# MLA attention loop reordered to run scores two query blocks ahead, and the two RWKV low-rank up-projections stacked on the two partition halves

A Trainium2 kernel in raw Bass, reviewed for correctness before it was run.

## The reference

~~~python
import jax, jax.numpy as jnp
from jax import lax
import numpy as np
D_MODEL = 1024
BATCH = 1
SEQ = 1024
DEPTH = 1
CHUNK = 64
Q_BLOCK = 128
EPS = 1e-6
NEG_INF = -1e30
MLA_HEADS = 4
MLA_NOPE = 128
MLA_ROPE = 64
MLA_V = 128
Q_LORA = 256
KV_LORA = 128
ROPE_THETA = 10000.0
RWKV_HEADS = 8
RWKV_HD = 64
RWKV_W = RWKV_HEADS * RWKV_HD
DECAY_LORA = 64
AAA_LORA = 64
GATE_LORA = 128
LNX_EPS = 64e-5
MLA_OUT = MLA_HEADS * MLA_V
MIX_W = MLA_OUT + RWKV_W
MLA_IN = Q_LORA + KV_LORA + MLA_ROPE
RWKV_IN = 3 * RWKV_W + DECAY_LORA + AAA_LORA + GATE_LORA
IN_COLS = MLA_IN + RWKV_IN
MEM_TOKENS = 256
XA_HEADS = 4
XA_HD = D_MODEL // XA_HEADS
PEER_HEADS = 8
N_KEYS = 128
N_EXPERTS = N_KEYS * N_KEYS
PEER_TOPK = 16
PEER_QDIM = 256
PEER_HALF = PEER_QDIM // 2
TOKEN_BLOCK = 128
kernel_name = "hybrid_mla_rwkv7_peer_block"
def _rmsnorm(x, g):
    xf = x.astype(jnp.float32)
    y = xf * lax.rsqrt(jnp.mean(xf * xf, axis=-1, keepdims=True) + EPS)
    return (y * g.astype(jnp.float32)).astype(x.dtype)
def _split(p, sizes):
    return jnp.split(p, np.cumsum(sizes)[:-1].tolist(), axis=-1)
def _rope(t, positions):
    d = t.shape[-1]
    inv = ROPE_THETA ** (-jnp.arange(0, d, 2, dtype=jnp.float32) / d)
    ang = positions.astype(jnp.float32)[..., None] * inv
    cos, sin = jnp.cos(ang)[:, :, None, :], jnp.sin(ang)[:, :, None, :]
    tf = t.astype(jnp.float32)
    t1, t2 = tf[..., : d // 2], tf[..., d // 2:]
    return jnp.concatenate([t1 * cos - t2 * sin, t1 * sin + t2 * cos], axis=-1).astype(t.dtype)
def _mla_group(p, positions, q_norm_g, kv_norm_g, w_uq, w_ukv):
    B, S, _ = p.shape
    c_q, c_kv, k_r = _split(p, [Q_LORA, KV_LORA, MLA_ROPE])
    q = (_rmsnorm(c_q, q_norm_g) @ w_uq).reshape(B, S, MLA_HEADS, MLA_NOPE + MLA_ROPE)
    kv = (_rmsnorm(c_kv, kv_norm_g) @ w_ukv).reshape(B, S, MLA_HEADS, MLA_NOPE + MLA_V)
    q_nope, q_rope = q[..., :MLA_NOPE], _rope(q[..., MLA_NOPE:], positions)
    k_nope, v = kv[..., :MLA_NOPE], kv[..., MLA_NOPE:]
    k_rope = jnp.broadcast_to(_rope(k_r[:, :, None, :], positions), (B, S, MLA_HEADS, MLA_ROPE))
    q = jnp.concatenate([q_nope, q_rope], axis=-1)
    k = jnp.concatenate([k_nope, k_rope], axis=-1)
    scale = (MLA_NOPE + MLA_ROPE) ** -0.5
    chunk_id = jnp.arange(S) // CHUNK
    outs = []
    for i in range(S // Q_BLOCK):
        s0, s1 = i * Q_BLOCK, (i + 1) * Q_BLOCK
        sc = jnp.einsum('bqhd,bkhd->bhqk', q[:, s0:s1], k[:, :s1],
                        preferred_element_type=jnp.float32) * scale
        mask = chunk_id[s0:s1, None] >= chunk_id[None, :s1]
        sc = jnp.where(mask[None, None], sc, NEG_INF)
        pr = jax.nn.softmax(sc, axis=-1).astype(v.dtype)
        outs.append(jnp.einsum('bhqk,bkhd->bqhd', pr, v[:, :s1]))
    return jnp.concatenate(outs, axis=1).reshape(B, S, MLA_OUT)
def _rwkv_scan(r, w, k, v, kk, a):
    B, S, H, N = r.shape
    def step(state, inp):
        r_t, w_t, k_t, v_t, kk_t, a_t = inp
        sa = jnp.einsum('bhvk,bhk->bhv', state, kk_t)
        state = (state * w_t[:, :, None, :]
                 - sa[..., None] * (kk_t * a_t)[:, :, None, :]
                 + v_t[..., None] * k_t[:, :, None, :])
        return state, jnp.einsum('bhvk,bhk->bhv', state, r_t)
    xs = tuple(jnp.moveaxis(t, 1, 0) for t in (r, w, k, v, kk, a))
    _, ys = lax.scan(step, jnp.zeros((B, H, N, N), jnp.float32), xs)
    return jnp.moveaxis(ys, 0, 1)
def _rwkv7_group(p, shift_mu, w0, w_up, a0, a_up, g_up, k_k, k_a, r_k, lnx_w, lnx_b):
    B, S, _ = p.shape
    f32 = jnp.float32
    p_prev = jnp.pad(p[:, :-1], ((0, 0), (1, 0), (0, 0)))
    p = p + (p_prev - p) * shift_mu
    r, k, v, wd, ad, gd = _split(p, [RWKV_W, RWKV_W, RWKV_W, DECAY_LORA, AAA_LORA, GATE_LORA])
    r, k, v = r.astype(f32), k.astype(f32), v.astype(f32)
    w_pre = (w0 + jnp.tanh(wd) @ w_up).astype(f32)
    decay = jnp.exp(-jnp.exp(-jax.nn.softplus(-w_pre) - 0.5))
    a = jax.nn.sigmoid((a0 + ad @ a_up).astype(f32))
    g = (jax.nn.sigmoid(gd) @ g_up).astype(f32)
    hs = lambda t: t.reshape(B, S, RWKV_HEADS, RWKV_HD)
    kk = hs(k * k_k.astype(f32))
    kk = kk / jnp.maximum(jnp.linalg.norm(kk, axis=-1, keepdims=True), 1e-12)
    k = k * (1.0 + (a - 1.0) * k_a.astype(f32))
    r, k, v, decay, a = hs(r), hs(k), hs(v), hs(decay), hs(a)
    y = _rwkv_scan(r, decay, k, v, kk, a)
    mu = jnp.mean(y, axis=-1, keepdims=True)
    var = jnp.mean(jnp.square(y - mu), axis=-1, keepdims=True)
    y = ((y - mu) * lax.rsqrt(var + LNX_EPS)).reshape(B, S, RWKV_W)
    y = y * lnx_w.astype(f32) + lnx_b.astype(f32)
    bonus = jnp.sum(r * k * r_k.astype(f32), axis=-1, keepdims=True) * v
    y = (y + bonus.reshape(B, S, RWKV_W)) * g
    return y.astype(p.dtype)
def _cross_attention(hn, memn, wq, wk, wv, wo):
    B, S, _ = hn.shape
    M = memn.shape[1]
    q = (hn @ wq).reshape(B, S, XA_HEADS, XA_HD)
    km = (memn @ wk).reshape(B, M, XA_HEADS, XA_HD)
    vm = (memn @ wv).reshape(B, M, XA_HEADS, XA_HD)
    sc = jnp.einsum('bqhd,bmhd->bhqm', q, km, preferred_element_type=jnp.float32) * XA_HD ** -0.5
    pr = jax.nn.softmax(sc, axis=-1).astype(vm.dtype)
    o = jnp.einsum('bhqm,bmhd->bqhd', pr, vm).reshape(B, S, D_MODEL)
    return o @ wo
def _peer(hn, w_query, sub_keys, expert_u, expert_v):
    B, S, D = hn.shape
    q = (hn @ w_query).reshape(B, S, PEER_HEADS, 2, PEER_HALF)
    s = jnp.einsum('bshpd,hpkd->bshpk', q, sub_keys, preferred_element_type=jnp.float32)
    v1, i1 = lax.top_k(s[..., 0, :], PEER_TOPK)
    v2, i2 = lax.top_k(s[..., 1, :], PEER_TOPK)
    cand = (v1[..., :, None] + v2[..., None, :]).reshape(B, S, PEER_HEADS, PEER_TOPK * PEER_TOPK)
    cv, ci = lax.top_k(cand, PEER_TOPK)
    e1 = jnp.take_along_axis(i1, ci // PEER_TOPK, axis=-1)
    e2 = jnp.take_along_axis(i2, ci % PEER_TOPK, axis=-1)
    expert = e1 * N_KEYS + e2
    gate = jax.nn.softmax(cv, axis=-1)
    T = B * S
    nb = T // TOKEN_BLOCK
    HK = PEER_HEADS * PEER_TOPK
    xb = hn.reshape(nb, TOKEN_BLOCK, D)
    ib = expert.reshape(nb, TOKEN_BLOCK, HK)
    gb = gate.reshape(nb, TOKEN_BLOCK, HK)
    def block(args):
        xt, it, gt = args
        u = expert_u[it]
        pre = jnp.einsum('tkd,td->tk', u, xt, preferred_element_type=jnp.float32)
        act = (jax.nn.gelu(pre, approximate=False) * gt).astype(xt.dtype)
        return jnp.einsum('tk,tkd->td', act, expert_v[it])
    return lax.map(block, (xb, ib, gb)).reshape(B, S, D)
def setup_inputs(seed: int = 0) -> dict:
    key = jax.random.key(seed)
    ks = iter(jax.random.split(key, 64))
    f32 = jnp.float32
    L = DEPTH
    def nrm(shape, scale):
        return jax.random.normal(next(ks), shape, f32) * scale
    def gain(shape):
        return 1.0 + nrm(shape, 0.02)
    x = nrm((BATCH, SEQ, D_MODEL), 1.0)
    mem = nrm((BATCH, MEM_TOKENS, D_MODEL), 1.0)
    offsets = jax.random.randint(next(ks), (BATCH, 1), 0, 4096, dtype=jnp.int32)
    positions = offsets + jnp.arange(SEQ, dtype=jnp.int32)[None, :]
    return {
        "x": x,
        "mem": mem,
        "positions": positions,
        "norm_mix_g": gain((L, D_MODEL)),
        "w_in": nrm((L, D_MODEL, IN_COLS), D_MODEL ** -0.5),
        "shift_mu": jax.random.uniform(next(ks), (L, RWKV_IN), f32),
        "q_norm_g": gain((L, Q_LORA)),
        "kv_norm_g": gain((L, KV_LORA)),
        "w_uq": nrm((L, Q_LORA, MLA_HEADS * (MLA_NOPE + MLA_ROPE)), Q_LORA ** -0.5),
        "w_ukv": nrm((L, KV_LORA, MLA_HEADS * (MLA_NOPE + MLA_V)), KV_LORA ** -0.5),
        "rw_w0": nrm((L, RWKV_W), 1.0),
        "rw_w_up": nrm((L, DECAY_LORA, RWKV_W), DECAY_LORA ** -0.5),
        "rw_a0": nrm((L, RWKV_W), 0.5),
        "rw_a_up": nrm((L, AAA_LORA, RWKV_W), AAA_LORA ** -0.5),
        "rw_g_up": nrm((L, GATE_LORA, RWKV_W), GATE_LORA ** -0.5),
        "rw_k_k": 0.85 + nrm((L, RWKV_W), 0.05),
        "rw_k_a": 1.0 + nrm((L, RWKV_W), 0.05),
        "rw_r_k": nrm((L, RWKV_HEADS, RWKV_HD), 0.1),
        "rw_lnx_w": gain((L, RWKV_W)),
        "rw_lnx_b": nrm((L, RWKV_W), 0.02),
        "w_out": nrm((L, MIX_W, D_MODEL), MIX_W ** -0.5),
        "norm_xa_g": gain((L, D_MODEL)),
        "norm_mem_g": gain((L, D_MODEL)),
        "xa_wq": nrm((L, D_MODEL, D_MODEL), D_MODEL ** -0.5),
        "xa_wk": nrm((L, D_MODEL, D_MODEL), D_MODEL ** -0.5),
        "xa_wv": nrm((L, D_MODEL, D_MODEL), D_MODEL ** -0.5),
        "xa_wo": nrm((L, D_MODEL, D_MODEL), D_MODEL ** -0.5),
        "norm_ffn_g": gain((L, D_MODEL)),
        "peer_wq": nrm((L, D_MODEL, PEER_HEADS * PEER_QDIM), D_MODEL ** -0.5),
        "peer_keys": nrm((L, PEER_HEADS, 2, N_KEYS, PEER_HALF), PEER_HALF ** -0.5),
        "expert_u": nrm((L, N_EXPERTS, D_MODEL), D_MODEL ** -0.5),
        "expert_v": nrm((L, N_EXPERTS, D_MODEL), 0.05),
        "final_norm_g": gain((D_MODEL,)),
    }
def reference(x, mem, positions, norm_mix_g, w_in, shift_mu, q_norm_g, kv_norm_g, w_uq, w_ukv,
              rw_w0, rw_w_up, rw_a0, rw_a_up, rw_g_up, rw_k_k, rw_k_a, rw_r_k, rw_lnx_w, rw_lnx_b,
              w_out, norm_xa_g, norm_mem_g, xa_wq, xa_wk, xa_wv, xa_wo,
              norm_ffn_g, peer_wq, peer_keys, expert_u, expert_v, final_norm_g):
    h = x
    for l in range(DEPTH):
        hn = _rmsnorm(h, norm_mix_g[l])
        p = hn @ w_in[l]
        p_mla, p_rwkv = p[..., :MLA_IN], p[..., MLA_IN:]
        y_mla = _mla_group(p_mla, positions, q_norm_g[l], kv_norm_g[l], w_uq[l], w_ukv[l])
        y_rwkv = _rwkv7_group(p_rwkv, shift_mu[l], rw_w0[l], rw_w_up[l], rw_a0[l], rw_a_up[l],
                              rw_g_up[l], rw_k_k[l], rw_k_a[l], rw_r_k[l], rw_lnx_w[l], rw_lnx_b[l])
        h = h + jnp.concatenate([y_mla, y_rwkv], axis=-1) @ w_out[l]
        hn = _rmsnorm(h, norm_xa_g[l])
        memn = _rmsnorm(mem, norm_mem_g[l])
        h = h + _cross_attention(hn, memn, xa_wq[l], xa_wk[l], xa_wv[l], xa_wo[l])
        hn = _rmsnorm(h, norm_ffn_g[l])
        h = h + _peer(hn, peer_wq[l], peer_keys[l], expert_u[l], expert_v[l])
    return _rmsnorm(h, final_norm_g)
_drawn_inputs = setup_inputs
def setup_inputs(seed=0):
    import zlib
    import numpy as np
    out = dict(_drawn_inputs(seed))
    spreads = {}
    factors = {'norm_mix_g': 4.177,
     'q_norm_g': 8.0,
     'kv_norm_g': 8.0,
     'rw_k_k': 32.295,
     'rw_k_a': 2.755,
     'rw_lnx_w': 23.355,
     'rw_lnx_b': 27.335,
     'norm_xa_g': 8.0,
     'norm_mem_g': 8.0,
     'norm_ffn_g': 64.0,
     'expert_u': 2.783,
     'final_norm_g': 7.502}
    for name, (base, spread) in spreads.items():
        noise = np.random.default_rng([zlib.crc32(name.encode()), seed]).standard_normal(out[name].shape)
        drawn = base * np.exp(spread * noise) if base else spread * noise
        out[name] = __import__('jax').numpy.asarray(drawn.astype(out[name].dtype))
    for name, factor in factors.items():
        out[name] = (out[name] * factor).astype(out[name].dtype)
    return out
~~~

## The kernel before

This version passed the check below.

Parts that the change does not touch are left out, as marked.

~~~python
from contextlib import ExitStack
import concourse.bass as bass
import numpy as np
from concourse import mybir
F32 = mybir.dt.float32
F32R = mybir.dt.float32r
I32 = mybir.dt.int32
U32 = mybir.dt.uint32
ALU = mybir.AluOpType
ACT = mybir.ActivationFunctionType
AX = mybir.AxisListType
P = 128
D = 1024
T = 1024
KC = D // P
NT = T // P
HALF = 512
EPS = 1e-6
MLA_HEADS = 4
ROPE = 64
Q_LORA = 256
KV_LORA = 128
RW = 512
PAIRS = 4
CH = 64
LNX_EPS = 64e-5
MEM = 256
XH = 4
PH = 8
NK = 128
TOPK = 16
CQ, CKV, RT, KT, VT, GT, KRWD, AD, NF = 0, 2, 3, 7, 11, 15, 16, 17, 18
COLS = {}
# ... lines 34 to 39 left out
NCOLS = _at
class Stage:
# ... lines 42 to 51 left out
    def sb(self, name, shape, dt=F32):
        return self.stack.enter_context(self.nc.sbuf_tensor(f"{self.name}_{name}", shape, dt))
    def psum(self, name, shape, dt=F32):
        return self.stack.enter_context(self.nc.psum_tensor(f"{self.name}_{name}", shape, dt))
    def sem(self, name):
        self.sems.append(self.nc.alloc_semaphore(f"{self.name}_{name}"))
        return self.sems[-1]
    def block(self):
        return self.stack.enter_context(self.nc.Block())
def col(consts, name, i=0, rows=P):
    c = COLS[name] + i
    return consts["cols"][0:rows, c:c + 1]
# ... lines 64 to 66 left out
TWO_PI = 2.0 * np.pi
TWO_PI_A = 6.28125
TWO_PI_B = float(np.float32(round((TWO_PI - TWO_PI_A) * 2 ** 21) / 2 ** 21))
TWO_PI_C = float(TWO_PI - TWO_PI_A - TWO_PI_B)
ROUNDER = 12582912.0
PI_BELOW = 3.1415925
# ... lines 73 to 88 left out
def build_constants(nc, consts, cols_d, x_d, xT, x_sums, weights, first_raw, positions, ang, sin):
    with Stage(nc, "const") as st:
# ... lines 91 to 98 left out
        def _(sp):
            sp.dma_start(consts["cols"][:, :], cols_d).then_inc(loaded, 16)
            sp.dma_start(pos_i[:, :], positions.broadcast_to([ROPE, T])).then_inc(pos_loaded, 16)
            for kc in range(KC):
                sp.dma_start(xT[:, kc, :], x_d[kc]).then_inc(x_loaded[kc], 16)
            sp.dma_start(first_raw[:, :], weights[0]).then_inc(raw_loaded, 16)
            sp.wait_ge(loaded, 16)
            sp.wait_ge(raw_loaded, 16)
        @block.scalar
# ... lines 108 to 125 left out
        def _(dve):
            dve.wait_ge(pos_loaded, 16)
            nc.vector.tensor_copy(ang[:, :], pos_i[:, :])
            dve.wait_ge(loaded, 16)
            dve.drain()
            nc.vector.tensor_scalar(ang[:, :], ang[:, :], col(consts, "inv", 0, ROPE), None, ALU.mult)
# ... lines 132 to 203 left out
class SplitInput:
    def __init__(self, nc, st, consts, src, gain=None, rstd=None, summed=None):
# ... lines 206 to 209 left out
        if gain:
# ... lines 211 to 215 left out
            self.std_ready, self.rstd_ready = st.sem("std_ready"), st.sem("rstd_ready")
    def highs(self, act, loaded=None):
        if loaded is not None:
            act.wait_ge(loaded, 16)
        for kc in range(KC):
            if self.gain:
# ... lines 222 to 258 left out
class Projection:
# ... lines 260 to 339 left out
    def products(self, pe, after=None):
# ... lines 341 to 366 left out
        self.pairs(pe, 1, self.n // 2, pair)
def project_in_stage(nc, consts, xT, x_sums, rstd, weights, first_raw, following, feats_d, feats):
    with Stage(nc, "pin") as st:
        x = SplitInput(nc, st, consts, xT, "mix", rstd, x_sums)
# ... lines 371 to 378 left out
        def _(sp):
# ... lines 380 to 385 left out
            for i, n in enumerate((NF // 2, NF // 2 - 1)):
                sp.wait_ge(stored[i], 16 * n)
            sp.dma_start(feats[:, :, :], feats_d[0:3].rearrange("f p t -> p f t")).then_inc(feats_loaded, 16)
            proj.load_following(sp)
            sp.wait_ge(feats_loaded, 16)
            for i in range(2):
                sp.wait_ge(shift_done, NF - 1 + i)
                sp.dma_start(feats_d[NF - 2 + i], shifted[i][:, :]).then_inc(stored[i], 16)
                sp.wait_ge(stored[i], 16 * (NF // 2 + 1))
        @block.tensor
# ... lines 396 to 402 left out
        def _(dve):
# ... lines 404 to 420 left out
            proj.takes(dve, take)
def mla_prepare_stage(nc, consts, feats, feats_d, ang, cos, sin, krope, wq, wkv, w_q, w_kv):
    with Stage(nc, "mprep") as st:
        sq = st.sb("sq", [P, 3, T])
# ... lines 425 to 437 left out
        def _(sp):
            sp.dma_start(kr[:, :], feats_d[KRWD, 0:64]).then_inc(loaded, 16)
            sp.dma_start(wq[:, :, :], w_q[0]).then_inc(w_loaded, 16)
            sp.dma_start(wkv[:, :], w_kv[0]).then_inc(w_loaded, 16)
            sp.wait_ge(w_loaded, 32)
        @block.scalar
        def _(act):
# ... lines 445 to 454 left out
        def _(pe):
# ... lines 456 to 462 left out
            last.then_inc(sums_ready, 1)
            pe.wait_ge(loaded, 16)
            for h in range(2):
                last = nc.tensor.matmul(rot_ps[:, h, :], consts["rot"][:, :], kr[:, h * HALF:(h + 1) * HALF],
# ... lines 467 to 476 left out
        def _(dve):
# ... lines 478 to 481 left out
            for w in range(2):
                part = slice(w * NT, (w + 1) * NT)
                nc.vector.tensor_tensor(diag[:, part, :], consts["ident"][:, :].unsqueeze(1).broadcast_to([P, NT, P]),
                                        std[:, part].unsqueeze(2).broadcast_to([P, NT, P]), ALU.mult
# ... lines 486 to 491 left out
            nc.vector.tensor_tensor(krope[:, :], krope[:, :], krot[:, :], ALU.add)
            for f, (gain, i) in enumerate((("qg", 0), ("qg", 1), ("kvg", 0))):
                dve.wait_ge(spread_ready, f // 2 + 1)
                nc.vector.scalar_tensor_tensor(out=feats[:, f, :], in0=feats[:, f, :], scalar=col(consts, gain, i),
                                               in1=spread[:, 2 * (f // 2):2 * (f // 2) + 2, :].rearrange(
                                                   "p a t -> p (a t)"), op0=ALU.mult, op1=ALU.mult)
def mla_stage(nc, consts, feats, cos, sin, krope, mix, wq, wkv, w_q, w_kv, gates_d):
# ... lines 499 to 503 left out
    with Stage(nc, "mla") as st:
# ... lines 505 to 536 left out
        def _(pe):
            def scores(h, i):
                pe.wait_ge(x_taken, h * takes + (1 + (3 if i == 0 else 3 + i)))
                dst = x[(i + 1) % 2]
# ... lines 541 to 563 left out
            with pe.Fori(0, MLA_HEADS) as h:
# ... lines 565 to 579 left out
                for a in range(2):
                    last = nc.tensor.matmul(x[0][:, a, :], consts["rot"][:, :], qraw[:, a * HALF:(a + 1) * HALF],
                                            start=True, stop=True)
                last.then_inc(x_full, 1)
                pe.wait_ge(x_taken, h * takes + 3)
                for a in range(2):
                    last = nc.tensor.matmul(x[1][:, a, :], wkv[:, 0:P], feats[:, CKV, a * HALF:(a + 1) * HALF],
                                            start=True, stop=True)
                last.then_inc(x_full, 1)
                pe.wait_ge(rope_done, h + 2)
                for i in range(NT):
                    last = nc.tensor.matmul(x[0][:, i // 4, (i % 4) * P:(i % 4 + 1) * P],
                                            feats[:, CKV, i * P:(i + 1) * P], wkv[:, P:2 * P], start=True, stop=True)
                last.then_inc(x_full, 1)
                scores(h, 0)
                for i in range(NT):
                    if i + 1 < NT:
                        scores(h, i + 1)
                    transposes(h, i)
                    weigh(h, i)
        @block.scalar
        def _(act):
            def exps(h, i):
                act.wait_ge(max_ready, h * NT + (i + 1))
                nc.scalar.activation(pr[i % 2][:, 0:keys(i)],
                                     x[(i + 1) % 2][:, :, :].rearrange("p a b -> p (a b)")[:, 0:keys(i)], ACT.Exp,
                                     bias=mx[:, i % 2:i % 2 + 1], scale=scale,
                                     accum_out=rsum[:, i % 2:i % 2 + 1]).then_inc(x_taken, 1)
            nc.scalar.activation(rsum[:, 0:1], consts["ones"][:, 0:1], ACT.Copy).then_inc(x_taken, 1)
            nc.scalar.activation(rsum[:, 1:2], consts["ones"][:, 0:1], ACT.Copy).then_inc(pt_taken, 2)
            with act.Fori(0, MLA_HEADS) as h:
                act.wait_ge(x_full, h * fills + 1)
                act.wait_ge(rope_done, h + 1)
                nc.scalar.activation(qraw[:, :], x[0][0:ROPE, :, :].rearrange("p a b -> p (a b)"),
                                     ACT.Copy).then_inc(x_taken, 1)
                act.wait_ge(x_full, h * fills + 2)
                nc.scalar.activation(qn[:, :], x[1][:, :, :].rearrange("p a b -> p (a b)"),
                                     ACT.Copy).then_inc(x_taken, 1)
                act.wait_ge(x_full, h * fills + 4)
                nc.scalar.activation(kn[:, :], x[1][:, :, :].rearrange("p a b -> p (a b)"),
                                     ACT.Copy).then_inc(x_taken, 1)
                act.wait_ge(x_full, h * fills + 5)
                act.wait_ge(po_taken, h * NT + 2)
                nc.scalar.activation(v[:, :, :].rearrange("p a b -> p (a b)"),
                                     x[0][:, :, :].rearrange("p a b -> p (a b)"), ACT.Copy).then_inc(x_taken, 1)
                exps(h, 0)
                for i in range(NT):
                    for g in range(groups[i]):
                        n = before[i] + g
                        if i >= 2 and g == 0:
                            act.wait_ge(po_full, h * NT + (i - 1))
                        act.wait_ge(pt_full, h * before[NT] + (n + 1))
                        m = min(4, i + 1 - 4 * g)
                        nc.scalar.activation(prT[i % 2][:, 4 * g:4 * g + m, :], pt[n % 2][:, 0:m, :],
                                             ACT.Copy).then_inc(pt_taken, 1)
                    if i + 1 < NT:
                        exps(h, i + 1)
        @block.vector
        def _(dve):
            def maxima(h, i):
                dve.wait_ge(x_full, h * fills + (6 + i))
                s = x[(i + 1) % 2][:, :, :].rearrange("p a b -> p (a b)")
                nc.vector.memset(s[0:64, keys(i) - 64:keys(i)], -1e30)
                dve.drain()
                nc.vector.tensor_reduce(mx[:, i % 2:i % 2 + 1], s[:, 0:keys(i)], AX.X, ALU.max)
                dve.drain()
                nc.vector.tensor_scalar(mx[:, i % 2:i % 2 + 1], mx[:, i % 2:i % 2 + 1], -scale, None,
                                        ALU.mult).then_inc(max_ready, 1)
            def normalise(h, i):
                dve.wait_ge(x_taken, h * takes + (1 + 4 + i + 1))
                nc.vector.reciprocal(rsum[:, i % 2:i % 2 + 1], rsum[:, i % 2:i % 2 + 1])
                dve.drain()
                nc.vector.tensor_scalar(pr[i % 2][:, 0:keys(i)], pr[i % 2][:, 0:keys(i)], rsum[:, i % 2:i % 2 + 1],
                                        None, ALU.mult).then_inc(probs_ready, 1)
            def output(h, i):
                dve.wait_ge(po_full, h * NT + (i + 1))
                nc.vector.tensor_copy(mix[:, bass.ds(h, 1), i * P:(i + 1) * P].rearrange("p a t -> p (a t)"),
                                      po[i % 2][:, 0:P]).then_inc(po_taken, 1)
            nc.vector.memset(mx[:, 0:1], 0.0).then_inc(rope_done, 1)
            nc.vector.memset(mx[:, 1:2], 0.0).then_inc(po_taken, 2)
            dve.drain()
            with dve.Fori(0, MLA_HEADS) as h:
                dve.wait_ge(x_taken, h * takes + 2)
                nc.vector.tensor_tensor(qr[:, :], qraw[:, :], cos[:, :], ALU.mult)
                dve.wait_ge(x_full, h * fills + 3)
                nc.vector.tensor_tensor(qrot[:, :], x[0][0:ROPE, :, :].rearrange("p a b -> p (a b)"), sin[:, :],
                                        ALU.mult)
                dve.drain()
                nc.vector.tensor_tensor(qr[:, :], qr[:, :], qrot[:, :], ALU.add).then_inc(rope_done, 1)
                maxima(h, 0)
                for i in range(NT):
                    normalise(h, i)
                    if i + 1 < NT:
                        maxima(h, i + 1)
                    if i >= 1:
                        output(h, i - 1)
                output(h, NT - 1)
def rwkv_stage(nc, consts, feats_d, w_up_d, a_up_d, g_up_d, mix):
    decay = float(np.exp(-0.5))
    W = PAIRS * P
    with Stage(nc, "rwkv") as st:
        w_up, a_up, g_up = st.sb("w_up", [64, RW]), st.sb("a_up", [64, RW]), st.sb("g_up", [P, RW])
        rkv = st.sb("rkv", [P, 12, P])
        gd = st.sb("gd", [P, P])
        wad = st.sb("wad", [64, 2, P])
        def tile4(name, n=1):
            return st.sb(name, [P, PAIRS * n, P])
        sgw, al, gate, cum, prev, rem = (tile4(x) for x in ("sgw", "al", "gate", "cum", "prev", "rem"))
        w_t, w_inv, w_prev, w_rem = (tile4(x) for x in ("w_t", "w_inv", "w_prev", "w_rem"))
        kkr, sqk, kap, b, ta, k2 = (tile4(x) for x in ("kkr", "sqk", "kap", "b", "ta", "k2"))
        nrm, nrm_wide = st.sb("nrm", [P, 2 * PAIRS]), st.sb("nrm_wide", [P, 2 * PAIRS, 64])
        ktrt = st.sb("ktrt", [P, PAIRS, 2, P])
        kh, bh, krm, brm, rk, bonus = (tile4(x) for x in ("kh", "bh", "krm", "brm", "rk", "bonus"))
        rhsU = st.sb("rhsU", [P, 2 * PAIRS, P])
        kr_t, br_t, v_t = (tile4(x) for x in ("kr_t", "br_t", "v_t"))
        gm = st.sb("gm", [P, 2 * PAIRS, 4, P])
        lb = [tile4(f"lb{e}") for e in range(2)]
        xi = [tile4(f"xi{e}") for e in range(2)]
        yi = [tile4(f"yi{e}") for e in range(2)]
        level_t = st.sb("level_t", [P, 6, P])
# ... lines 700 to 709 left out
        def sem(name, n):
            per_tile[name] = (st.sem(name), n)
            return name
        for name, n in (("loaded", 64), ("pre", 2), ("biased", 2), ("gated", 1), ("sig", 2), ("cums", 1), ("kk", 1),
                        ("sqk", 1), ("norms", 1), ("sqrt", 1), ("floor", 1), ("inverse", 1), ("wide", 1), ("spread", 1), ("k2", 1), ("exps", 4), ("ktrt", 1), ("khbh", 1),
                        ("rem", 1), ("rk", 2), ("kept", 1), ("gate_mm", 1), ("gate", 1), ("bonus_mm", 1), ("bonus", 1),
                        ("trans", 4), ("trans_taken", 4), ("gram", 8), ("masked", 8), ("lb_mm", 2), ("lb", 2),
# ... lines 717 to 720 left out
            sem(name, n)
        w_loaded, masks_made, blocks_seen = (st.sem(x) for x in ("w_loaded", "masks_made", "blocks_seen"))
        block = st.block()
        def inc(ins, name, n=1):
# ... lines 725 to 731 left out
        class Tile:
# ... lines 733 to 737 left out
            def tokens(self):
                if isinstance(self.t, int):
                    return slice((self.t + self.ahead) * P, (self.t + self.ahead + 1) * P)
                return bass.ds(self.t * P + self.ahead * P, P)
        def each_tile(eng, prepare, matrices, solve):
            first = Tile(eng, 0)
            for step in range(7):
                prepare(first, step, None)
            matrices(first, None)
            with eng.Fori(0, NT - 1) as t:
                this, following = Tile(eng, t), Tile(eng, t, 1)
                solve(this, lambda step: prepare(following, step, this))
                matrices(following, this)
            solve(Tile(eng, NT - 1), lambda step: None)
        @block.sync
        def _(sp):
            def load(tok, before):
                inc(sp.dma_start(rkv[:, :, :], feats_d[RT:GT, :, tok].rearrange("f p t -> p f t")), "loaded", 16)
                inc(sp.dma_start(wad[:, 0, :], feats_d[KRWD, 64:P, tok]), "loaded", 16)
                inc(sp.dma_start(wad[:, 1, :], feats_d[AD, 0:64, tok]), "loaded", 16)
                if before:
                    before.wait("gate_mm", 1)
                inc(sp.dma_start(gd[:, :], feats_d[GT, :, tok]), "loaded", 16)
            sp.dma_start(w_up[:, :], w_up_d).then_inc(w_loaded, 16)
            sp.dma_start(a_up[:, :], a_up_d).then_inc(w_loaded, 16)
            sp.dma_start(g_up[:, :], g_up_d).then_inc(w_loaded, 16)
            load(slice(0, P), None)
            with sp.Fori(0, NT - 1) as t:
                start = sp.snap(t * P + P)
                Tile(sp, t).wait("bonus", 1)
                load(bass.ds(start, P), Tile(sp, t))
        @block.tensor
        def _(pe):
            def prepare(w, step, before):
                if step == 1:
                    w.wait("gated", 1)
                    if before:
                        before.wait("gate", 1)
                    for f in range(PAIRS):
                        last = nc.tensor.matmul(bank[6][:, f, :], w_up[:, f * P:(f + 1) * P], wad[:, 0, :],
                                                start=True, stop=True)
                    inc(last, "pre")
                    for f in range(PAIRS):
                        last = nc.tensor.matmul(bank[7][:, f, :], a_up[:, f * P:(f + 1) * P], wad[:, 1, :],
                                                start=True, stop=True)
                    inc(last, "pre")
                if step == 3:
                    w.wait("biased", 1)
                    w.wait("sqk", 1)
                    heads = consts["headones"][:, :].rearrange("p (e c) -> p e c", c=64)[:, :, 0]
                    for f in range(PAIRS):
                        last = nc.tensor.matmul(bank[6][:, 0, 2 * f:2 * f + 2], sqk[:, f, :], heads, start=True,
                                                stop=True)
                    inc(last, "norms")
                if step == 4:
                    w.wait("wide", 1)
                    for f in range(PAIRS):
                        last = nc.tensor.matmul(bank[6][:, f, :],
                                                nrm_wide[:, 2 * f:2 * f + 2, :].rearrange("p e c -> p (e c)"),
                                                consts["ident"][:, :], start=True, stop=True)
                    inc(last, "spread")
                if step == 5:
                    w.wait("ktrt", 1)
            def matrices(w, before):
                w.wait("sqrt", 1)
                w.wait("biased", 2)
                for n, (src, after) in enumerate(((lambda f: ktrt[:, f, 0, :], "ktrt"), (lambda f: krm[:, f, :], "rem"),
                                                  (lambda f: brm[:, f, :], "rem"),
                                                  (lambda f: rkv[:, 8 + f, :], "rem"))):
# ... lines 807 to 823 left out
                for h in range(2 * PAIRS):
                    f, rows = h // 2, slice(64 * (h % 2), 64 * (h % 2) + 64)
                    if h >= 4:
                        w.wait("masked", h - 3)
                    nc.tensor.matmul(bank[2 + h % 4][:, 0:2, :], kh[rows, f, :], ktrt[rows, f, :, :],
                                     start=True, stop=True)
                    inc(nc.tensor.matmul(bank[2 + h % 4][:, 2:4, :], bh[rows, f, :], ktrt[rows, f, :, :],
                                         start=True, stop=True), "gram")
                w.wait("trans_taken", 4)
                for f in range(PAIRS):
                    for e in range(2):
                        rows = slice(64 * e, 64 * e + 64)
                        last = nc.tensor.matmul(bank[6 + e][:, f, :], ktrt[rows, f, 0, :], bh[rows, f, :],
                                                start=True, stop=True)
                        if f == PAIRS - 1:
# ... lines 839 to 849 left out
            def solve(w, prepare_next):
                for l in range(1, 6):
# ... lines 852 to 861 left out
                    if l == 1:
                        w.wait("inv_t", 1)
                        for f in range(PAIRS):
                            last = nc.tensor.matmul(bank[6][:, f, :], g_up[:, f * P:(f + 1) * P], gd[:, :],
                                                    start=True, stop=True)
                        inc(last, "gate_mm")
# ... lines 868 to 888 left out
                w.wait("nu", 2)
                chunk = [slice(0, 64), slice(64, 128)]
                for f in range(PAIRS):
                    for c in range(2):
# ... lines 893 to 907 left out
                for h in range(2 * PAIRS):
                    f, rows = h // 2, slice(64 * (h % 2), 64 * (h % 2) + 64)
                    last = nc.tensor.matmul(bank[4][rows, f, :], nu[:, 0, h, :], gm[:, h, 3, :], start=True, stop=True)
                inc(last, "q_mm")
                for h in range(2 * PAIRS):
                    f, rows = h // 2, slice(64 * (h % 2), 64 * (h % 2) + 64)
                    nc.tensor.matmul(bank[5][rows, f, :], flat(v_t)[:, h * 64:(h + 1) * 64], gm[:, h, 1, :],
                                     start=(h < 2), stop=False, skip_group_check=True)
                    nc.tensor.matmul(bank[5][rows, f, :], nu[:, 1, h, :], gm[:, h, 3, :],
                                     start=False, stop=False, skip_group_check=True)
                w.wait("q1", 1)
                for c in range(2):
# ... lines 920 to 930 left out
                        last = nc.tensor.matmul(bank[6 + c][:, f, :], at[c][:, f, :], state[c][:, f, :],
                                                start=True, stop=True)
                    inc(last, "chain")
            pe.wait_ge(w_loaded, 48)
            each_tile(pe, prepare, matrices, solve)
            w = Tile(pe, NT - 1)
            w.wait("y", 1)
            inc(nc.tensor.matmul(flat(bank[0]), consts["headones"][:, :], flat(ysb), start=True, stop=True), "mean")
            w.wait("sqy", 1)
            inc(nc.tensor.matmul(flat(bank[1]), consts["headones"][:, :], flat(sqy), start=True, stop=True), "var")
        @block.scalar
        def _(act):
            def prepare(w, step, before):
                if step == 0:
                    w.wait("loaded", 64)
                    nc.scalar.activation(wad[:, 0, :], wad[:, 0, :], ACT.Tanh)
                    inc(nc.scalar.activation(gd[:, :], gd[:, :], ACT.Sigmoid), "gated")
                if step == 2:
                    w.wait("biased", 1)
                    inc(nc.scalar.activation(flat(sgw), flat(sgw), ACT.Sigmoid), "sig")
                    w.wait("biased", 2)
                    inc(nc.scalar.activation(flat(al), flat(al), ACT.Sigmoid), "sig")
                    w.wait("kk", 1)
                    inc(nc.scalar.activation(flat(sqk), flat(kkr), ACT.Square), "sqk")
                if step == 3:
                    w.wait("norms", 1)
                    inc(nc.scalar.activation(nrm[:, :], bank[6][:, 0, 0:2 * PAIRS], ACT.Sqrt), "sqrt")
                    w.wait("cums", 1)
                    if before:
                        before.wait("diag", 2)
                    for out, x in ((w_prev, prev), (w_t, cum)):
                        inc(nc.scalar.activation(flat(out), flat(x), ACT.Exp, scale=-decay), "exps")
                if step == 5:
                    for out, x, sign in ((w_inv, cum, 1.0), (w_rem, rem, -1.0)):
                        inc(nc.scalar.activation(flat(out), flat(x), ACT.Exp, scale=sign * decay), "exps")
            def norm_squares(w):
                w.wait("yc", 1)
# ... lines 968 to 973 left out
            def matrices(w, before):
                for n, dst in enumerate((rhsU[:, :, 0:64], kr_t, br_t, v_t)):
                    w.wait("trans", n + 1)
                    src = bank[6 + n % 2]
# ... lines 978 to 1017 left out
        def _(pool):
            def prepare(w, step, before):
                if step == 0:
                    w.wait("loaded", 64)
                    inc(nc.gpsimd.tensor_tensor(kkr[:, :, :], rkv[:, 4:8, :], cols_over(consts, "kk", PAIRS, P),
                                                ALU.mult), "kk")
# ... lines 1024 to 1068 left out
            def matrices(w, before):
# ... lines 1070 to 1074 left out
                if before:
                    before.wait("at", 2)
                w.wait("exps", 4)
                for c in range(2):
                    end = w_t[:, :, c * CH + CH - 1:c * CH + CH].broadcast_to([P, PAIRS, P])
# ... lines 1080 to 1093 left out
        def _(dve):
            def prepare(w, step, before):
                if step == 1:
                    w.wait("pre", 1)
                    inc(nc.vector.tensor_tensor(sgw[:, :, :], bank[6][:, :, :], cols_over(consts, "w0", PAIRS, P),
                                                ALU.add), "biased")
                    w.wait("pre", 2)
                    inc(nc.vector.tensor_tensor(al[:, :, :], bank[7][:, :, :], cols_over(consts, "a0", PAIRS, P),
                                                ALU.add), "biased")
# ... lines 1103 to 1125 left out
                if step == 4:
# ... lines 1127 to 1129 left out
                    nc.vector.scalar_tensor_tensor(out=flat(b), in0=flat(kap), scalar=-1.0, in1=flat(al), op0=ALU.mult,
                                                   op1=ALU.mult)
                    w.wait("exps", 2)
                    if before:
                        before.wait("kept", 1)
                    nc.vector.tensor_tensor(ktrt[:, :, 0, :], kap[:, :, :], w_prev[:, :, :], ALU.mult)
                    inc(nc.vector.tensor_tensor(ktrt[:, :, 1, :], rkv[:, 0:4, :], w_t[:, :, :], ALU.mult), "ktrt")
                if step == 5:
                    dve.drain()
                    w.wait("exps", 4)
                    nc.vector.tensor_tensor(flat(krm), flat(k2), flat(w_rem), ALU.mult)
                    inc(nc.vector.tensor_tensor(flat(brm), flat(b), flat(w_rem), ALU.mult), "rem")
# ... lines 1142 to 1216 left out
def residual_stage(nc, consts, name, weights, acts, src, dst, first_raw, following, partial, load=None, memory=None):
    with Stage(nc, name) as st:
# ... lines 1219 to 1231 left out
        def _(sp):
            proj.first_loads(sp)
            if load is not None:
                sp.dma_start(src[:, :, :], load.rearrange("k p t -> p k t")).then_inc(loaded, 16)
            if memory is not None:
                sp.dma_start(memn[:, :, :], mem_d.rearrange("k p t -> p k t")).then_inc(mem_loaded, 16)
# ... lines 1238 to 1281 left out
        def _(dve):
            proj.first_lows(dve)
            if load is not None:
                dve.wait_ge(loaded, 16)
            def take(i, tile):
                at = bass.ds(tile, 1) if not isinstance(tile, int) else slice(tile, tile + 1)
# ... lines 1288 to 1366 left out
def cross_attention_stage(nc, consts, qo, k, v):
    hd = D // XH
    scale = float(hd ** -0.5)
    with Stage(nc, "xa") as st:
# ... lines 1371 to 1399 left out
        def _(pe):
            def scores(h, s):
                if s == 0:
                    pe.wait_ge(q_in, h + 1)
# ... lines 1404 to 1437 left out
        def _(act):
            def exps(h, s):
                act.wait_ge(max_ready, h * 2 + (s + 1))
                for i in range(4):
# ... lines 1442 to 1461 left out
        def _(dve):
            def maxima(h, s):
                dve.drain()
                dve.wait_ge(s_full, h * 2 + (s + 1))
# ... lines 1466 to 1491 left out
DENSE = NT - 2
PASSES = ((0, 1, 2), (3, 4, 5))
EARLY_SLOTS, PASS_SLOTS = 148, 28
RING_IN, RING_OUT = 8, 6
TD = DENSE * P
HD = TD // 2
UNITS = NT * PH
PIECES = 6
SPARSE = NT - DENSE
SLOTS = SPARSE * PH * TOPK
GROUP = 2
HOME_ROWS = 4
WT = 2 * PH
FIRST_UNIT = 3
# ... lines 1506 to 1519 left out
def peer_stage(nc, consts, h, high, low, rstd, first_raw, w_query, keys_d, expert_u, expert_uv, fin_row, scores_d, hidden_d, gates_d, h_d,
               out, low_home, high_home):
    LOW = -3.0e38
    RING = 3
# ... lines 1524 to 1526 left out
    OUT = WT + NK
    with Stage(nc, "peer") as st:
# ... lines 1529 to 1540 left out
        with ExitStack() as home:
            keys = home.enter_context(nc.sbuf_tensor("peer_keys", [P, WT, NK], F32))
            sq = home.enter_context(nc.sbuf_tensor("peer_sq", [P, T], F32))
        xrow = [st.sb(f"xrow{i}", [P, D]) for i in range(SPARSE)]
        acc = [st.sb(f"acc{i}", [P, D]) for i in range(SPARSE)]
        with ExitStack() as home:
            q = [home.enter_context(nc.sbuf_tensor(f"peer_q{i}", [P, T], F32)) for i in range(2)]
            s = [home.enter_context(nc.sbuf_tensor(f"peer_s{i}", [P, NT, NK], F32)) for i in range(2)]
        with ExitStack() as home:
            early_rows = low_home["rows"] + [home.enter_context(nc.sbuf_tensor(f"peer_rows{i}", [P, 2 * D], F32))
# ... lines 1551 to 1616 left out
        row_end = max(sums_at) + 1
        def rows(p):
            if p < EARLY_SLOTS:
                return early_rows[p % RING_IN], early_ready[p % RING_IN], p // RING_IN + 1
# ... lines 1621 to 1755 left out
        def _(pe):
# ... lines 1757 to 1781 left out
            def sum_squares():
# ... lines 1783 to 1787 left out
                last.then_inc(sq_summed, 1)
            def scores(j):
                if j == 0:
                    pe.wait_ge(keys_ready, 16)
# ... lines 1792 to 1884 left out
        def _(act):
# ... lines 1886 to 1917 left out
            def row_gelu(slot):
                if slot in gelu_at:
                    g = gelu_at[slot]
                    part = slice(GROUP * g, GROUP * g + GROUP)
                    act.wait_ge(pre_done, GROUP * g + GROUP)
                    nc.scalar.activation(pre[:, part], pre[:, part], ACT.Gelu).then_inc(gel_done, 1)
            def highs_out(q):
                act.wait_ge(in_ready[q % 3], 48 * (q // 3 + 1))
# ... lines 1926 to 2006 left out
        def _(dve):
# ... lines 2008 to 2094 left out
            def row_hidden(slot):
# ... lines 2096 to 2100 left out
                for p in range(GROUP * g, GROUP * g + GROUP):
                    buffer, ready, use = rows(p)
                    dve.wait_ge(ready, 16 * use)
                    nc.vector.tensor_tensor_reduce(out=buffer[:, 0:D], in0=buffer[:, 0:D], in1=xrow[row_place(p)[0]][:, :], scale=1.0,
                                                   scalar=0.0, op0=ALU.mult, op1=ALU.add,
                                                   accum_out=pre[:, p:p + 1]).then_inc(pre_done, 1)
            def row_sums(slot):
                if slot not in sums_at:
# ... lines 2109 to 2213 left out
def build(nc, a, out):
    with ExitStack() as ctx:
        def sb(name, shape, dt=F32):
            return ctx.enter_context(nc.sbuf_tensor(name, shape, dt))
# ... lines 2218 to 2221 left out
        lower = deep.enter_context(nc.sbuf_tensor("act_lower", [P, KC, T], F32))
        front = ctx.enter_context(ExitStack())
        for name, shape in (("headones", [P, P]), ("rot", [ROPE, P]), ("mask4", [P, 4, P]), ("level", [P, 6, P]),
                            ("lower", [P, P]), ("scanmask", [P, 4 * P])):
            consts[name] = front.enter_context(nc.sbuf_tensor(name, shape, F32))
        feats_d = nc.dram_tensor("feats_d", (NF, P, T), F32).ap()
        scores_d = nc.dram_tensor("scores_d", (NT * PH, P, 2, NK), F32).ap()
        h_d = nc.dram_tensor("h_d", (KC, P, T), F32).ap()
        hidden_d = nc.dram_tensor("hidden_d", (NK, P, T), F32).ap()
        gates_d = nc.dram_tensor("gates_d", (NK, P, T), F32).ap()
        with ExitStack() as mla:
            feats = mla.enter_context(nc.sbuf_tensor("feats", [P, 3, T], F32))
            cos = mla.enter_context(nc.sbuf_tensor("cos", [ROPE, T], F32))
            sin = mla.enter_context(nc.sbuf_tensor("sin", [ROPE, T], F32))
            krope = mla.enter_context(nc.sbuf_tensor("krope", [ROPE, T], F32))
            ang = mla.enter_context(nc.sbuf_tensor("ang", [ROPE, T], F32))
            wq = mla.enter_context(nc.sbuf_tensor("wq", [P, 2, P + ROPE], F32))
            wkv = mla.enter_context(nc.sbuf_tensor("wkv", [P, 2 * P], F32))
            with nc.psum_tensor("x_sums", [P, 2, HALF], F32) as x_sums:
# ... lines 2241 to 2247 left out
        with ExitStack() as late:
            upper = late.enter_context(nc.sbuf_tensor("act_upper", [P, KC, T], F32))
            k = late.enter_context(nc.sbuf_tensor("k", [P, XH, 2 * MEM], F32))
            v = late.enter_context(nc.sbuf_tensor("v", [P, XH, 2 * MEM], F32))
            with ExitStack() as memory:
                memn = memory.enter_context(nc.sbuf_tensor("memn", [P, KC, MEM], F32))
                first_wk = memory.enter_context(nc.sbuf_tensor("first_wk", [P, KC, D // XH], F32))
# ... lines 2255 to 2260 left out
        high = deep.enter_context(nc.sbuf_tensor("high", [P, KC, T], F32R))
        low = deep.enter_context(nc.sbuf_tensor("low", [P, KC, T], F32R))
        deep.close()
        with ExitStack() as home:
            rows = [home.enter_context(nc.sbuf_tensor(f"rows{i}", [P, 2 * D], F32)) for i in range(HOME_ROWS)]
# ... lines 2266 to 2270 left out
def layout(inputs):
# ... lines 2272 to 2274 left out
    def tiles(w):
        return blocks(w, P).reshape(-1, P, KC * P)
    def vec(name, rows=P):
        return np.asarray(inputs[name]).reshape(-1, rows).T
    a = {k: np.asarray(v) for k, v in inputs.items()}
# ... lines 2280 to 2317 left out
def kernel(**inputs):
# ... lines 2319 to 2322 left out
    for name, arr in layout(inputs).items():
        arrays[f"in_{name}"] = arr
        aps[name] = nc.dram_tensor(f"in_{name}", arr.shape, mybir.dt.from_np(arr.dtype), kind="ExternalInput").ap()
    out = nc.dram_tensor("out_0", (T, D), F32, kind="ExternalOutput").ap()
# ... lines 2327 to 2330 left out
~~~

## The change

In the MLA stage, the tensor engine now issues the scores of two query blocks before the loop. It then issues block i+2 between the transposes and the weighted sum of block i, so it has work while probabilities are copied. ScalarE and VectorE are reordered to match: exponentials, maxima and normalisation run two blocks ahead, and each output copy follows the normalisation of block i+2. In the RWKV stage, the decay and gate low-rank weights and inputs share one 128-partition tile each. Their K=64 matmuls alternate between the lower and upper row groups of the array and write banks 6 and 7, so neighbouring matmuls can overlap.

~~~diff
--- before.py
+++ after.py
@@ -591,12 +591,13 @@
                     last = nc.tensor.matmul(x[0][:, i // 4, (i % 4) * P:(i % 4 + 1) * P],
                                             feats[:, CKV, i * P:(i + 1) * P], wkv[:, P:2 * P], start=True, stop=True)
                 last.then_inc(x_full, 1)
                 scores(h, 0)
+                scores(h, 1)
                 for i in range(NT):
-                    if i + 1 < NT:
-                        scores(h, i + 1)
                     transposes(h, i)
+                    if i + 2 < NT:
+                        scores(h, i + 2)
                     weigh(h, i)
         @block.scalar
         def _(act):
             def exps(h, i):
@@ -622,8 +623,9 @@
                 act.wait_ge(po_taken, h * NT + 2)
                 nc.scalar.activation(v[:, :, :].rearrange("p a b -> p (a b)"),
                                      x[0][:, :, :].rearrange("p a b -> p (a b)"), ACT.Copy).then_inc(x_taken, 1)
                 exps(h, 0)
+                exps(h, 1)
                 for i in range(NT):
                     for g in range(groups[i]):
                         n = before[i] + g
                         if i >= 2 and g == 0:
@@ -631,10 +633,10 @@
                         act.wait_ge(pt_full, h * before[NT] + (n + 1))
                         m = min(4, i + 1 - 4 * g)
                         nc.scalar.activation(prT[i % 2][:, 4 * g:4 * g + m, :], pt[n % 2][:, 0:m, :],
                                              ACT.Copy).then_inc(pt_taken, 1)
-                    if i + 1 < NT:
-                        exps(h, i + 1)
+                    if i + 2 < NT:
+                        exps(h, i + 2)
         @block.vector
         def _(dve):
             def maxima(h, i):
                 dve.wait_ge(x_full, h * fills + (6 + i))
@@ -665,24 +667,24 @@
                 nc.vector.tensor_tensor(qrot[:, :], x[0][0:ROPE, :, :].rearrange("p a b -> p (a b)"), sin[:, :],
                                         ALU.mult)
                 dve.drain()
                 nc.vector.tensor_tensor(qr[:, :], qr[:, :], qrot[:, :], ALU.add).then_inc(rope_done, 1)
-                maxima(h, 0)
+                for i in range(2):
+                    maxima(h, i)
+                    normalise(h, i)
                 for i in range(NT):
-                    normalise(h, i)
-                    if i + 1 < NT:
-                        maxima(h, i + 1)
-                    if i >= 1:
-                        output(h, i - 1)
-                output(h, NT - 1)
+                    if i + 2 < NT:
+                        maxima(h, i + 2)
+                        normalise(h, i + 2)
+                    output(h, i)
 def rwkv_stage(nc, consts, feats_d, w_up_d, a_up_d, g_up_d, mix):
     decay = float(np.exp(-0.5))
     W = PAIRS * P
     with Stage(nc, "rwkv") as st:
-        w_up, a_up, g_up = st.sb("w_up", [64, RW]), st.sb("a_up", [64, RW]), st.sb("g_up", [P, RW])
+        wa_up, g_up = st.sb("wa_up", [P, RW]), st.sb("g_up", [P, RW])
         rkv = st.sb("rkv", [P, 12, P])
         gd = st.sb("gd", [P, P])
-        wad = st.sb("wad", [64, 2, P])
+        wad = st.sb("wad", [P, P])
         def tile4(name, n=1):
             return st.sb(name, [P, PAIRS * n, P])
         sgw, al, gate, cum, prev, rem = (tile4(x) for x in ("sgw", "al", "gate", "cum", "prev", "rem"))
         w_t, w_inv, w_prev, w_rem = (tile4(x) for x in ("w_t", "w_inv", "w_prev", "w_rem"))
@@ -752,15 +754,15 @@
         @block.sync
         def _(sp):
             def load(tok, before):
                 inc(sp.dma_start(rkv[:, :, :], feats_d[RT:GT, :, tok].rearrange("f p t -> p f t")), "loaded", 16)
-                inc(sp.dma_start(wad[:, 0, :], feats_d[KRWD, 64:P, tok]), "loaded", 16)
-                inc(sp.dma_start(wad[:, 1, :], feats_d[AD, 0:64, tok]), "loaded", 16)
+                inc(sp.dma_start(wad[0:64, :], feats_d[KRWD, 64:P, tok]), "loaded", 16)
+                inc(sp.dma_start(wad[64:P, :], feats_d[AD, 0:64, tok]), "loaded", 16)
                 if before:
                     before.wait("gate_mm", 1)
                 inc(sp.dma_start(gd[:, :], feats_d[GT, :, tok]), "loaded", 16)
-            sp.dma_start(w_up[:, :], w_up_d).then_inc(w_loaded, 16)
-            sp.dma_start(a_up[:, :], a_up_d).then_inc(w_loaded, 16)
+            sp.dma_start(wa_up[0:64, :], w_up_d).then_inc(w_loaded, 16)
+            sp.dma_start(wa_up[64:P, :], a_up_d).then_inc(w_loaded, 16)
             sp.dma_start(g_up[:, :], g_up_d).then_inc(w_loaded, 16)
             load(slice(0, P), None)
             with sp.Fori(0, NT - 1) as t:
                 start = sp.snap(t * P + P)
@@ -773,15 +775,13 @@
                     w.wait("gated", 1)
                     if before:
                         before.wait("gate", 1)
                     for f in range(PAIRS):
-                        last = nc.tensor.matmul(bank[6][:, f, :], w_up[:, f * P:(f + 1) * P], wad[:, 0, :],
-                                                start=True, stop=True)
-                    inc(last, "pre")
-                    for f in range(PAIRS):
-                        last = nc.tensor.matmul(bank[7][:, f, :], a_up[:, f * P:(f + 1) * P], wad[:, 1, :],
-                                                start=True, stop=True)
-                    inc(last, "pre")
+                        for low_rank, rows in enumerate((slice(0, 64), slice(64, P))):
+                            last = nc.tensor.matmul(bank[6 + low_rank][:, f, :], wa_up[rows, f * P:(f + 1) * P],
+                                                    wad[rows, :], start=True, stop=True)
+                            if f == PAIRS - 1:
+                                inc(last, "pre")
                 if step == 3:
                     w.wait("biased", 1)
                     w.wait("sqk", 1)
                     heads = consts["headones"][:, :].rearrange("p (e c) -> p e c", c=64)[:, :, 0]
@@ -942,9 +942,9 @@
         def _(act):
             def prepare(w, step, before):
                 if step == 0:
                     w.wait("loaded", 64)
-                    nc.scalar.activation(wad[:, 0, :], wad[:, 0, :], ACT.Tanh)
+                    nc.scalar.activation(wad[0:64, :], wad[0:64, :], ACT.Tanh)
                     inc(nc.scalar.activation(gd[:, :], gd[:, :], ACT.Sigmoid), "gated")
                 if step == 2:
                     w.wait("biased", 1)
                     inc(nc.scalar.activation(flat(sgw), flat(sgw), ACT.Sigmoid), "sig")
~~~

## The check

The check is the build for the chip, then a run in the instruction-level simulator with its race detector on. The run must end, and the outputs must be finite and agree with the reference within bounds. The ways it can end:

A. it passes
B. a data race: two accesses to the same memory (SBUF, PSUM or DRAM) that nothing orders, a PSUM bank conflict among them
C. a semaphore race: a wait that different increments can meet, or an increment or clear that is not ordered with a wait and can change what the wait sees
D. deadlock or hang: instructions wait on each other for ever, whether the build finds the cycle, the simulator stops, or the run times out
E. NaN or inf turns up in an output or on the way
F. wrong values: finite, but they differ from the reference by more than the check allows
G. a read of memory that was never written or still holds another tile's data, or an access out of bounds
H. the build refuses the kernel: no space, an operand or instruction that the hardware rules do not allow, or a check of the builder such as low-precision accumulation
I. the chip stops the program with an error

## The review, before the run

S, M, E, N, T, C, W and O below stand for scores, maxima, exps, normalise, transposes, the prT copies, weigh and output.

**MLA counts.**
- `x_taken` starts at 1, and each head adds qraw, qn, kn, v and eight E, so 12. E(i) brings it to `h*takes + 6 + i`, which is what `normalise` waits for.
- `scores` waits for 4 when i=0 (kn out of x[1]), 5 when i=1 (v out of x[0]), and 4+i otherwise, which is E(i-2). S(i) overwrites the x buffer that S(i-2) used, so the formula already fits a distance of two.
- S, M, E, N and O each still run once per block in ascending order. The waits `6 + i` on `x_full`, `i + 1` on `max_ready` and `i + 1` on `po_full` therefore keep their meaning.
- All eight outputs are issued. The loop runs O(0) to O(7), and only the M/N pair is guarded by `i + 2 < NT`.

**Reused buffers.**
- `pr[i%2]`: E(i+2) overwrites it after C(i). Every group of C(i) waits for `pt_full`, so T(i) has finished reading. N(i+2) waits for E(i+2). E(1) before the loop touches only pr[1]. At the next head, C6 and C7 precede E0 and E1.
- `rsum[:, i%2]`: E(i+2) waits for `max_ready` from M(i+2), which follows N(i) on VectorE with drains between.
- `mx[:, i%2]`: M(i+2) follows N(i), which waited for E(i), the last reader.
- `prT[i%2]`: the wait on `po_full` at `h * NT + (i - 1)` means W(i-2) is done. Across heads, the v copy waits until `po_taken` shows every earlier output.
- `po[i%2]`: O(i-2) runs after N(i), and W(i) comes later. The waits in `weigh` are not shown, but the count of O is unchanged.
- x banks: M(i) reads before E(i) through `max_ready`, and E(i) precedes S(i+2) through `x_taken`. PE therefore never writes a bank being read.

**Deadlock.** The orders are:
- PE: S0 S1 T0 S2 W0 T1 S3 W1 …
- ScalarE: E0 E1 C0 E2 C1 E3 …
- VectorE: M0 N0 M1 N1 M2 N2 O0 M3 N3 O1 …

M2 needs S2, which sits behind T0; T0 needs only N0, already past. E2 follows C0, which needs T0. O0 needs W0, which needs C0. In general W(i) needs O(i-2), which follows N(i). N(i) needs E(i), which needs C(i-2) and S(i), both earlier. S(i+2), placed before W(i), needs only E(i). At the tail, C7 needs W5, W5 needs C5 and O3, and O3 follows N5. No cycle appears, and the head boundary waits keep the same counts.

**RWKV.**
- The four loads still add 64 to `loaded`, and the three weight loads add 48 to `w_loaded`. Both halves of `wad` and `wa_up` are written before use.
- Tanh covers `wad[0:64, :]` only; the second half stays raw, as before.
- Operands agree: lhsT is [64,128], rhs is [64,128], both at partition 0 or both at 64. The Gram matmuls already use that placement (`kh[rows, f, :]`).
- `pre` still gains two per tile. The first increment is on the last bank 6 matmul, the second on the last bank 7 matmul. VectorE may read bank 6 while PE finishes bank 7, but those are different banks.
- The Trainium skill's PSUM page warns that different row tiles must not write one bank at once. Here each row group keeps its own bank, as in the existing `bank[6 + e]` loop.
- Earlier contents of banks 6 and 7 are guarded by the same two waits as before, with none formerly between the groups.
- The next load into `wad` still waits for `bonus`.
- SBUF use falls by about 2.5 KiB per partition, so space is no concern.

**Numerics.** Every product and its reduction order is unchanged.

**Least trusted place.** The waits inside `transposes` and `weigh` are not shown. They would have to depend on the old interleaving to fail, and the visible initial credits (`pt_taken` 2, `po_taken` 2) suggest plain counts.

A 91%, B 3%, C 1%, D 2%, E 0.5%, F 1%, G 0.5%, H 0.5%, I 0.5%.

Forecast: A.

## The result

The version passed the check. It also gave the right result on a Trainium2 chip.

## Why

The version passed the simulator check and gave the right result on a Trainium2 chip. No run with a part left out is shown, so which wait carries the load is argued from the code.

**What moved in MLA.** Write S, T, W for scores, transposes, weigh; E, C for exps and the prT copies; M, N, O for maxima, normalise, output.
- PE went from S0 S1 T0 W0 S2 T1 to S0 S1 T0 S2 W0 T1. The opening pair is the same; S(i+2) and W(i) changed places.
- ScalarE went from E0 C0 E1 C1 to E0 E1 C0 E2 C1.
- VectorE went from M2 O0 N2 to M2 N2 O0.

Each routine still runs once per block in ascending order. Waits such as `h * fills + (6 + i)` and `h * NT + (i + 1)` therefore keep their meaning.

**Score banks.** S(i) writes `x[(i + 1) % 2]`, the pair that E(i-2) read. Before head 0, `x_taken` holds 1. The qraw, qn, kn and v copies take it to 5, and E0 to 6. S1 waits for 5, which is v out of x[0]. S2 waits for 6, which is E0. The formula already fitted this distance. A value of 4 for S1 would have let it overwrite x[0] before v was copied out.

**Probabilities.** E(i+2) overwrites `pr[i % 2]`, which T(i) reads. On ScalarE it follows C(i), which waits on `pt_full` for every group of block i. It also waits on `max_ready` from M(i+2). That follows S(i+2), which PE issues after T(i).

**Row statistics.** E(i+2) rewrites `rsum[:, i % 2]`. M(i+2) follows N(i) on VectorE, and `dve.drain()` stands before its increment of `max_ready`. M(i+2) may rewrite `mx[:, i % 2]` because N(i) waited for E(i). Without its `max_ready` wait, E(i+2) could have read the scores and `mx` before M(i+2) had masked and reduced them.

**prT and head boundary.** C(i) waits on `po_full` for W(i-2). The first copies of a head are covered by `act.wait_ge(po_taken, h * NT + 2)`, which needs all earlier outputs. The VectorE loop still issues O0 to O7; in that loop only M and N sit under `if i + 2 < NT:`.

**No cycle.** In code order, O(i-2) stands after N(i) on VectorE, and W(i) stands after S(i) on PE. W(i) may write `po[i % 2]` again only after O(i-2) (its own wait is in a left-out line), hence after N(i) and E(i). E(i) follows C(i-2) and needs M(i), which needs S(i) and follows O(i-3); all of these are reachable before W(i). The printed wait of S(i+2), now ahead of W(i), is on E(i).

**RWKV.** Both operands of each product use the same `rows`, 0:64 or 64:P, as `kh[rows, f, :]` and `ktrt[rows, f, :, :]` already did. Row group 0 writes only bank 6 and row group 64 only bank 7, through `bank[6 + low_rank]`. The Trainium skill's page on PSUM says that different row tiles must not write one bank at once. One shared bank would have invited that collision.

`inc(last, "pre")` runs for both values of `low_rank` at the last f, so the count stays two. Outside the `if`, it would have run eight times and VectorE could have read unwritten columns. Placed after the inner loop but still under the test on `f`, it would have counted one and the wait for 2 would have hung.

Both halves of `wad` are ordered through `w.wait("loaded", 64)` on ScalarE and then "gated" on PE. Tanh is cut to `wad[0:64, :]`; over the whole tile it would have altered the `a` input and given wrong values.

**Not settled.** The waits inside `transposes` and `weigh`, and some of those on earlier uses of banks 6 and 7, are in left-out lines. No timing is shown, so any gain is unknown.

## On a chip

The skill's PSUM page says colliding accesses to one bank and quadrant raise an error on the chip, and its TensorE page says tiles on different row groups overlap in time; a simulator pass alone leaves open how the bank 6 and bank 7 products overlap in real timing. Here a chip run is reported as right, which closes the question for the runs made, though not for every timing.

## The review in hindsight

The forecast of A was right. The deciding step was reading the waits as counts: "so the formula already fits a distance of two" rests on its list of `x_taken` counts, with S(i) held by E(i-2) from i=2 on. The second was the general chain "W(i) needs O(i-2), which follows N(i)", which closed deadlock for every block and not only the first.

The RWKV part also checked the right thing, one bank per row group and two "pre" increments at the last f.

One real flaw lies in the intent written with it. It calls the stacked weights "decay and gate low-rank". The upper half is `a_up`, whose product has `a0` added; the gate uses `g_up`, which stays in its own tile. The slip did not touch the argument.

The review also did not say that PE already issued S0 and S1 before T0. Setting the old and new orders side by side shows that only S(i+2) and W(i) swapped on PE, which shortens the PE part of the argument; ScalarE and VectorE still have to be checked.

## What to carry to other kernels

When a software pipeline is reordered across engines, write the old and new order of each engine side by side and recount each wait as "which instruction does this value name". If the increments of a semaphore still come from the same instructions in the same sequence, its wait values keep their meaning; a semaphore that several routines increment needs this check across all of them. Then check also each reused buffer's last reader, by which wait its next writer is held, and whether the swapped pairs close a cycle. When small matmuls are placed on different row groups, check that both operands start on the same partitions and that two row groups of one tiling mode do not write the same PSUM bank and quadrant without a wait or an explicit drain between them.
